# A change to a kernel

A Trainium2 kernel in Tile. Each change is traced through the code before it is run; then its result is given, and at the end why.

## The inputs

From the reference program:

~~~python
D_MODEL = 1024
BATCH = 1
SEQ = 256
DEPTH = 1
HEAD_DIM = 64
ROT_DIM = HEAD_DIM // 4
ROPE_THETA = 500000.0
NORM_EPS = 1e-6
NSA_HEADS = 8
NSA_KV_GROUPS = 2
NSA_GROUP_SIZE = NSA_HEADS // NSA_KV_GROUPS
CMP_BLOCK = 32
CMP_STRIDE = 16
SEL_BLOCK = 64
SEL_TOPN = 16
WINDOW = 512
NSA_Q_CHUNK = 32
MOBA_HEADS = 8
MOBA_BLOCK = 256
MOBA_TOPK = 3
MOBA_Q_CHUNK = 16
D_FF = 4 * D_MODEL
NSA_WIDTH = NSA_HEADS * HEAD_DIM
KV_WIDTH = NSA_KV_GROUPS * HEAD_DIM
MOBA_WIDTH = MOBA_HEADS * HEAD_DIM
OFF_KV = NSA_WIDTH
OFF_GN = OFF_KV + 6 * KV_WIDTH
OFF_M = OFF_GN + 3 * NSA_HEADS
OFF_GM = OFF_M + 3 * MOBA_WIDTH
IN_WIDTH = OFF_GM + 2 * D_MODEL
kernel_name = "hybrid_nsa_moba_gated_block"
_drawn_inputs = setup_inputs
def setup_inputs(seed: int = 0) -> dict:
    key = jax.random.key(seed)
    ks = jax.random.split(key, 17)
    f32 = jnp.float32
    def nrm(k, shape, fan_in):
        return jax.random.normal(k, shape, f32) * (fan_in ** -0.5)
    def gain(k, shape):
        return 1.0 + 0.01 * jax.random.normal(k, shape, f32)
    L = DEPTH
    return {
        "x": jax.random.normal(ks[0], (BATCH, SEQ, D_MODEL), f32),
        "norm1_g": gain(ks[1], (L, D_MODEL)),
        "w_in": nrm(ks[2], (L, D_MODEL, IN_WIDTH), D_MODEL),
        "cmp_pe_k": 0.02 * jax.random.normal(ks[3], (L, CMP_BLOCK, HEAD_DIM), f32),
        "cmp_pe_v": 0.02 * jax.random.normal(ks[4], (L, CMP_BLOCK, HEAD_DIM), f32),
        "cmp_k_w1": nrm(ks[5], (L, CMP_BLOCK * HEAD_DIM, HEAD_DIM), CMP_BLOCK * HEAD_DIM),
        "cmp_k_w2": nrm(ks[6], (L, HEAD_DIM, HEAD_DIM), HEAD_DIM),
        "cmp_v_w1": nrm(ks[7], (L, CMP_BLOCK * HEAD_DIM, HEAD_DIM), CMP_BLOCK * HEAD_DIM),
        "cmp_v_w2": nrm(ks[8], (L, HEAD_DIM, HEAD_DIM), HEAD_DIM),
        "w_up_nsa": nrm(ks[9], (L, NSA_WIDTH, D_MODEL), NSA_WIDTH),
        "w_up_moba": nrm(ks[10], (L, MOBA_WIDTH, D_MODEL), MOBA_WIDTH),
        "w_out": nrm(ks[11], (L, D_MODEL, D_MODEL), D_MODEL),
        "norm2_g": gain(ks[12], (L, D_MODEL)),
        "w_ff1": nrm(ks[13], (L, D_MODEL, D_FF), D_MODEL),
        "w_ff2": nrm(ks[14], (L, D_FF, D_MODEL), D_FF),
        "norm_f_g": gain(ks[15], (D_MODEL,)),
    }
def setup_inputs(seed=0):
    import zlib
    import numpy as np
    out = dict(_drawn_inputs(seed))
    spreads = {}
    factors = {'norm1_g': 8.0, 'cmp_pe_k': 24.138, 'cmp_pe_v': 64.0, 'norm2_g': 32.715, 'norm_f_g': 32.15}
    for name, (base, spread) in spreads.items():
        noise = np.random.default_rng([zlib.crc32(name.encode()), seed]).standard_normal(out[name].shape)
        drawn = base * np.exp(spread * noise) if base else spread * noise
        out[name] = __import__('jax').numpy.asarray(drawn.astype(out[name].dtype))
    for name, factor in factors.items():
        out[name] = (out[name] * factor).astype(out[name].dtype)
    return out
~~~

## The kernel

This version passes the check below. Parts that the changes do not touch are left out, as marked.

~~~python
from contextlib import ExitStack
import concourse.bass as bass
import concourse.tile as tile
from concourse import mybir
from concourse._compat import with_exitstack
from concourse.masks import make_identity
F32 = mybir.dt.float32
F32R = mybir.dt.float32r
AF = mybir.ActivationFunctionType
ALU = mybir.AluOpType
AX = mybir.AxisListType.X
NEG = -3.0e38
NWARM = 14
EPS = 1e-6
NCMP = 15
NSEVEN = 14
CHUNKS = (
    [(s, i, n) for i in range(2) for s, n in (("kva", 1536), ("kvb", 1632))]
    + [(s, i, 2048) for s in ("q", "qm", "km", "vm") for i in range(2)]
    + [("gm", i, 2048) for i in range(8)]
    + [("upn", i, 2048) for i in range(2)]
    + [("upm", i, 2048) for i in range(2)]
# ... lines 23 to 27 left out
NCH = len(CHUNKS)
C_Q, C_QM, C_KM, C_VM, C_GM, C_UPN, C_UPM, C_WOUT, C_FF = (
    4, 6, 8, 10, 12, 20, 22, 24, 28)
K_MASK, K_COS, K_SIN, K_CMP, K_BDK, K_BDV, K_N = 0, 128, 160, 192, 222, 252, 380
S_PE, S_W2, S_N = 0, 32, 160
@with_exitstack
def hybrid_layer(ctx: ExitStack, tc: tile.TileContext, gxd, xr, w, w1c, small, const, gf, out):
    nc = tc.nc
    act, dve, pool, pe = nc.scalar, nc.vector, nc.gpsimd, nc.tensor
    PS = bass.MemoryType.PSUM
    wp = ctx.enter_context(tc.tile_pool(name="wp", bufs=3))
    cp = ctx.enter_context(tc.tile_pool(name="cp", bufs=1))
    ps = ctx.enter_context(tc.tile_pool(name="ps", bufs=1, space=PS))
    at_stack = ExitStack()
    ap_ = at_stack.enter_context(tc.tile_pool(name="att", bufs=1))
    early_stack = ExitStack()
    ps_e = early_stack.enter_context(tc.tile_pool(name="ps_e", bufs=1, space=PS))
    ctx.enter_context(tc.manual_schedule())
    def bank(tag, name):
        return ps.tile([128, 512], F32, name=name, tag=tag)
    turn = {"acc": ["acc0", "acc1"], "tp": ["tp", "yb"]}
    def next_bank(kind):
        t = turn[kind]
        t.append(t.pop(0))
        return bank(t[-1], kind)
    def acc_tile():
        return next_bank("acc")
    def tp_tile():
        return next_bank("tp")
    pools = {}
    def s_tile(x):
        if "s" not in pools:
            early_stack.close()
            pools["s"] = at_stack.enter_context(tc.tile_pool(name="ps_s", bufs=1, space=PS))
        return pools["s"].tile([128, 2, 512], F32, name="S" + "ab"[x])
    raw, hi, lo = {}, {}, {}
    def raw_tile(c):
        raw[c] = wp.tile([128, 2048], F32, name="raw", bufs=4)
    def load_part(c, i, parts, m=1, queue=nc.sync):
        sec, j, n = CHUNKS[c]
        a, b = i * n // parts, (i + m) * n // parts
        queue.dma_start(raw[c][:, a:b], w[sec][j, :, a:b])
    def load(n):
        if n < NCH:
            c = n ^ 1 if C_FF + 4 <= n < C_FF + 2 + 2 * NSEVEN else n
            raw_tile(c)
            load_part(c, 0, 1)
    def split(c, part, parts=2, which=""):
# ... lines 76 to 78 left out
        if c not in hi:
            hi[c] = wp.tile([128, 2048], F32R, name="whi")
            lo[c] = wp.tile([128, 2048], F32R, name="wlo")
        a, b = part * n // parts, (part + 1) * n // parts
        if which != "l":
            act.activation(hi[c][:, a:b], raw[c][:, a:b], AF.Copy)
        if which != "h":
            dve.tensor_tensor(lo[c][:, a:b], raw[c][:, a:b], hi[c][:, a:b].bitcast(F32),
                              op=ALU.subtract)
    ident = cp.tile([128, 128], F32, name="ident")
    mhalf = cp.tile([128, 4], F32, name="mhalf")
    ones = cp.tile([128, 2], F32, name="ones")
    sm = cp.tile([128, S_N], F32, name="sm")
    kc_ = cp.tile([128, K_N], F32, name="kc")
    kE = ap_.tile([128, 2, 16, 32], F32, name="kE")
    raw1 = ap_.tile([128, 64], F32, name="raw1")
    gsum = ap_.tile([128, 32], F32, name="gsum")
    bdk = ap_.tile([128, 32], F32, name="bdk")
    w1 = ap_.tile([128, 2, 16, 64], F32, name="w1", tag="w1")
    xsq = ap_.tile([128, 8, 256], F32, name="xsq", tag="early")
    gx = cp.tile([128, 16 + 2048], F32, name="gx")
    raw_tile(0)
    raw_tile(1)
    def x_part(a, b):
        c0, c1 = (16 + 256 * a if a else 0), 16 + 256 * b
        nc.sync.dma_start(gx[:, c0:c1], gxd[:, c0:c1])
# ... lines 105 to 123 left out
    one = nc.const_aps.tensor(1.0, [128, 160], F32)
    pe.matmul(warm[:, 0:160], one[:, 0:128], one, start=True, stop=True, skip_group_check=True)
    for _ in range(NWARM):
        pe.transpose(warm[:, 0:128], ident, ident)
    dve.tensor_reduce(gsum, ident.rearrange("p (g i) -> p i g", g=4), op=ALU.add, axis=AX)
    pool.memset(ones, 1.0)
    pool.memset(kE[:, :, :, 30:32], 0.0)
    pool.memset(bdk[:, 30:32], 0.0)
    xT = gx[:, 16:].rearrange("p (k q) -> p k q", k=8)
    load(3)
    load(4)
    load(5)
    nc.sync.dma_start(sm, small)
    nc.sync.dma_start(kc_, const)
    g1, g2 = gx[:, 0:8], gx[:, 8:16]
    pe_sb = sm[:, S_PE:S_PE + 32].rearrange("p (s l) -> p s l", s=2)
    w2 = sm[:, S_W2:S_W2 + 128]
    cmask = kc_[:, K_MASK:K_MASK + 128]
    cos = kc_[:, K_COS:K_COS + 32].rearrange("p (t d) -> p t d", t=2)
    sin = kc_[:, K_SIN:K_SIN + 32].rearrange("p (t d) -> p t d", t=2)
    cmpm = kc_[:, K_CMP:K_CMP + 30].rearrange("p (t i) -> p t i", t=2)
    def act_tiles(name):
        return [cp.tile([128, 2048 + e], F32R, name=name + n, tag="act" + n.upper())
                for n, e in (("h", 128), ("l", 16))]
    def act_views(tiles, o):
        return (a[:, o:o + 2048].rearrange("p (k q) -> p k q", k=8) for a in tiles)
    h_tiles = act_tiles("hT")
    hTh, hTl = act_views(h_tiles, 16)
    for kt in range(8):
        act.activation(hTh[:, kt, :], xT[:, kt, :], AF.Copy, scale=g1[:, kt:kt + 1])
        if kt == 0:
            hi[0] = wp.tile([128, 2048], F32R, name="whi")
            lo[0] = wp.tile([128, 2048], F32R, name="wlo")
            dve.tensor_copy(hi[0][:, 0:384], raw[0][:, 0:384])
            split(0, 0, 4, "l")
        dve.scalar_tensor_tensor(hTl[:, kt, :], xT[:, kt, :], g1[:, kt:kt + 1],
                                 hTh[:, kt, :].bitcast(F32), op0=ALU.mult, op1=ALU.subtract)
        if kt:
            split(kt // 4 * 2, kt % 4, 4)
        if kt < 4:
            split(1, kt, 4)
    stat = cp.tile([128, 8], F32, name="stat")
    rstd = cp.tile([128, 2], F32, name="rstd")
    rstd8 = cp.tile([128, 2], F32, name="rstd8")
    def row_squares(i):
        a = slice(2 * i, 2 * i + 2)
        act.activation(xsq[:, a], xT[:, a], AF.Square)
    def row_sums(a, b, n):
        dve.tensor_tensor(xsq[:, a:a + n], xsq[:, a:a + n], xsq[:, b:b + n], op=ALU.add)
    def row_norm():
        tp = tp_tile()
        for t in range(2):
            mm(tp[:, 2 * t:2 * t + 2], xsq[:, 0, t * 128:(t + 1) * 128], ones, True, True)
        dve.tensor_scalar(stat[:, 0:2], tp[:, 0:4:2], 1.0 / 1024, EPS, op0=ALU.mult, op1=ALU.add)
        pool.tensor_tensor(rstd, stat[:, 0:2], mhalf[:, 0:2], op=ALU.pow)
    ev = []
    def at(pos, f, *a):
        ev.append((pos, f, a))
    def run_slot(mms):
        n = len(mms)
        es = sorted(ev, key=lambda e: e[0])
        ev.clear()
        j = 0
# ... lines 187 to 194 left out
    def paired(v):
        return v.rearrange("p (a b) -> p b a", a=2)
    def tok(v, turned=False):
        return v.rearrange("p (m b a) -> p m a b" if turned else "p (m a b) -> p m a b",
                           a=2, b=128)
    def mm(o, l, r, start, stop):
        if len(r.shape) > len(o.shape):
            o = o.rearrange("p (b a) -> p b a", a=2)
        pe.matmul(o, l, r, start=start, stop=stop, skip_group_check=True)
    def mm3(o, lh, ll, rh, rl, first, last):
        return [lambda: mm(o, lh, rh, first, False),
                lambda: mm(o, lh, rl, False, False),
                lambda: mm(o, ll, rh, False, last)]
    def mm3_halves(o, lh, ll, rh, rl, first, last):
        r = mm3(o, lh, ll, rh, rl, first, last)[:int(first)]
        return r + [m for x in range(2)
                    for m in mm3(o[:, 256 * x:256 * x + 256], lh, ll,
                                 *(v[:, 128 * x:128 * x + 128] for v in (rh, rl)),
                                 first, last)[int(first):]]
    def xstat(c, n, accs, kts, ks=range(4), x=None, last=7):
        r = []
        xh, xl = x or (hTh, hTl)
        h, l = hi[c], lo[c]
        order = [(t, k) for t in range(2) for k in ks]
        if c < 6 or c == C_WOUT:
            order.sort(key=lambda e: e[1])
        for t, k in order:
            kt = kts[k]
            if True:
                lh, ll = (a[:, kt, t * 128:(t + 1) * 128] for a in (xh, xl))
                r += mm3(accs[t][:, :n], lh, ll, paired(h[:, k * n:(k + 1) * n]),
                         paired(l[:, k * n:(k + 1) * n]), kt == 0, kt == last)
        return r
    def wstat(o, c, off, nk, ncol, ah, al, ks=None, first=0, last=None):
        r = []
        last = nk - 1 if last is None else last
        for k in (range(nk) if ks is None else ks):
            a = k * ncol + off
            r += mm3(o, hi[c][:, a:a + 128], lo[c][:, a:a + 128], paired(ah[:, k, :]),
                     paired(al[:, k, :]), k == first, k == last)
        return r
    def split_events(c, hs, ls):
        for i in range(2):
            at(hs[i], split, c + 2, i, 2, "h")
        for i in range(2):
            if ls[i] <= 1:
                at(ls[i], split, c + 2, i, 2, "l")
        if ls[1] <= 1:
            at(max(ls) + 0.05, load, c + 6)
    def std_events(c):
        if c == C_QM + 1:
            split_events(c, (0.0, 0.51), (0.3, 0.52))
        elif c == C_VM + 1:
            split_events(c, (0.0, 0.06), (0.09, 0.6))
        elif 9 <= c < 20 and c % 2:
            split_events(c, (0.0, 0.07 if c == 13 else 0.06), (0.09, 0.46))
        elif 9 <= c < 20:
            split_events(c, (0.0, 0.45), (0.3, 0.8 if c > 10 else 0.92))
        else:
            split_events(c, (0.0, 0.45), (0.3, 0.46))
    kva = ap_.tile([128, 2, 128], F32, name="kva")
    kcd = ap_.tile([128, 2, 4, 2, 64], F32, name="kcd")
    kvb = ap_.tile([128, 2, 408], F32, name="kvb")
    vm = ap_.tile([128, 2, 512], F32, name="vm")
    tm = {"kva": kva, "kvb": kvb, "vm": vm}
    def evac_twice(t, acc):
        act.activation(kcd[:, t], acc[:, 0:256].rearrange("p (a d) -> p a d", a=4)[:, :, None, :]
                       .to_broadcast([128, 4, 2, 64]), AF.Copy, scale=rstd[:, t:t + 1])
    def q_scale():
        act.activation(rstd8, rstd, AF.Copy, scale=0.125)
        act.activation(stat[:, 4:6], rstd, AF.Copy, scale=0.5)
    def evac_tm(sec, t, acc, n):
        if sec == "kva":
            acc, n = acc[:, 256:384], 128
        r = rstd8 if sec in ("q", "qm") else rstd
        act.activation(tm[sec][:, t, :], acc[:, :n], AF.Copy, scale=r[:, t:t + 1])
    def rope(z, nh):
        v = z.rearrange("p t (h d) -> p t h d", d=64)
        b = lambda a: a[:, :, None, :].to_broadcast([128, 2, nh, a.shape[-1]])
        tb = ap_.tile([128, 2, 8, 16], F32, name="rope")[:, :, :nh, :]
        for o, i in ((0, 8), (8, 0)):
            dve.tensor_tensor(tb[:, :, :, o:o + 8], v[:, :, :, i:i + 8], b(sin[:, :, o:o + 8]),
                              op=ALU.mult)
        dve.tensor_tensor(v[:, :, :, 0:16], v[:, :, :, 0:16], b(cos), op=ALU.mult)
        dve.tensor_tensor(v[:, :, :, 0:16], v[:, :, :, 0:16], tb, op=ALU.add)
    def transp_heads(src, dst, *parts):
        turn_heads(src, *parts)
        turned_evac(dst, *parts)
    def turn_heads(src, *parts):
        tps = U["turned"] = [tp_tile() for _ in parts]
        for i, tp in zip(parts, tps):
            for j in range(2):
                for t in range(2):
                    pe.transpose(tp[:, j * 256 + t * 128:j * 256 + t * 128 + 128],
                                 src[:, t, (2 * i + j) * 128:(2 * i + j + 1) * 128], ident)
    def turned_evac(dst, *parts):
        for i, tp in zip(parts, U["turned"]):
            heads_evac(tp.rearrange("p (a q) -> p a q", a=2), dst, i)
    def heads_evac(v, dst, i):
        ps = slice(2 * i, 2 * i + 2)
        if not isinstance(dst, tuple):
            if i == 0:
                act.activation(dst[:, ps, :], v, AF.Copy)
            else:
                dve.tensor_copy(dst[:, ps, :], v)
            return
        split_evac(v, tuple(d[:, ps, :] for d in dst))
    def split_evac(v, dst):
        h, l = dst
        act.activation(h, v, AF.Copy)
        dve.tensor_tensor(l, v, h.bitcast(F32), op=ALU.subtract)
    def qk_tiles(name, n):
        return tuple(ap_.tile([128, n, 256], F32R, name=name + x) for x in "hl")
    def transp_k(src, dst):
        tp = tp_tile()
        for t in range(2):
            pe.transpose(tp[:, t * 128:(t + 1) * 128], src[:, t, :], ident)
        split_evac(tp[:, None, 0:256], dst)
    bdv = [ap_.tile([128, 4, 128], F32R, name="bdv" + x) for x in "hl"]
    bdv_sum = xsq[:, 0:2].rearrange("p a (g d) -> p (a g) d", d=128)
    gl = ap_.tile([128, 4, 30], F32, name="gl")
    gates = (ap_.tile([128, 56], F32, name="gates")[:, 0:48]
             .rearrange("p (b q t h) -> p b q t h", b=3, q=4, t=2))
    U = {}
    def cmp_gather():
        tps = [tp_tile() for _ in range(2)]
        for s, tp in enumerate(tps):
            for g in range(2):
                for t in range(2):
                    pe.transpose(tp[:, g * 256 + t * 128:g * 256 + t * 128 + 128],
                                 kcd[:, t, 2 * s + g].rearrange("p a d -> p (a d)"), ident)
            U["kc", s] = tp
    def gather_evac(s):
        tp = U["kc", s]
        for l2 in range(2):
            p0 = l2 * 64
            v = tp[p0:p0 + 64, l2:]
            v = bass.AP(tensor=v.tensor, offset=v.offset,
                        ap=[list(v.ap[0]), [256, 2], [2, 16], [16, 15]])
            o = kE[p0:p0 + 64, s, :, 0:30].rearrange("p l (g i) -> p g l i", g=2)
            dve.tensor_tensor(
                o, v, pe_sb[p0:p0 + 64, s, None, :, None].to_broadcast([64, 2, 16, 15]),
                op=ALU.add)
    def cmp_mlp1():
        tp = tp_tile()
        for l in range(16):
            for s in range(2):
                g = 64 * s + 32 * (l % 2)
                mm(tp[g:g + 32, 0:64], kE[:, s, l, :], w1[:, s, l, :], l < 2, l >= 14)
        act.activation(raw1, tp[:, 0:64], AF.Copy)
    def cmp_sum():
        tp = tp_tile()
        for s in range(2):
            r = slice(s * 64, (s + 1) * 64)
            mm(tp[r, 0:30], raw1[r, :], gsum[r, 0:30], True, True)
        act.activation(gl[:, 0], tp[:, 0:30], AF.Copy)
        dve.tensor_tensor(gl[:, 1], gl[:, 0], gl[:, 0], op=ALU.mult)
        dve.tensor_scalar(gl[:, 1], gl[:, 1], 0.044715, 1.0, op0=ALU.mult, op1=ALU.add)
        dve.tensor_tensor(gl[:, 1], gl[:, 1], gl[:, 0], op=ALU.mult)
        act.activation(gl[:, 2], gl[:, 1], AF.Tanh, scale=0.7978845608028654)
        dve.scalar_tensor_tensor(gl[:, 3], gl[:, 2], 1.0, gl[:, 0], op0=ALU.add, op1=ALU.mult)
    def cmp_mlp2():
        tk = tp_tile()
        mm(tk[:, 0:30], w2[0:64, :], gl[0:64, 3, :], True, True)
        groups = [slice(g * 32, g * 32 + 30) for g in range(4)]
        for r in groups:
            mm(tk[r, 128:256], gl[64:128, 3, :], w2[64:128, :], True, True)
        dve.tensor_tensor(bdk[:, 0:30], tk[:, 0:30], kc_[:, K_BDK:K_BDK + 30], op=ALU.mult)
        for g, r in enumerate(groups):
            dve.tensor_tensor(bdv_sum[r, g, :], tk[r, 128:256], kc_[r, K_BDV:K_BDV + 128],
                              op=ALU.mult)
    def bdv_high():
        act.activation(bdv[0], bdv_sum, AF.Copy)
    def bdv_low():
        dve.tensor_tensor(bdv[1], bdv_sum, bdv[0].bitcast(F32), op=ALU.subtract)
    def gate_evac():
        for t in range(2):
            g = kvb[:, t, 384:408].rearrange("p (b q h) -> p b q h", b=3, q=4)
            act.activation(gates[:, :, :, t, :], g, AF.Tanh, scale=0.5)
        f = gates.rearrange("p b q t h -> p (b q t h)")
        dve.tensor_scalar(f, f, 1.0, 0.5, op0=ALU.add, op1=ALU.mult)
    qT = ap_.tile([128, 4, 256], F32, name="qT", tag="qT")
    qrT, qmT, kmT = (qk_tiles(n, 4) for n in ("qr", "qm", "km"))
    kswT = qk_tiles("ksw", 2)
    pcs = ap_.tile([128, 2, 4, 32], F32, name="pcs")
    pool.memset(pcs[:, :, :, 30:32], 0.0)
    st4 = (ap_.tile([128, 112], F32, name="st4")[:, 0:64]
           .rearrange("p (a b h) -> p a b h", a=4, h=2))
    def cmp_scores():
        tp = ps_e.tile([128, 512], F32, name="kvbacc0")
        for p in range(4):
            mm(tp[32 * p:32 * p + 32, 0:256], bdk, qT[:, p, :], True, True)
        act.activation(kva.rearrange("p t d -> p (t d)"), tp[:, 0:256], AF.Copy)
    def cmp_softmax():
        tp = ps_e.tile([128, 512], F32, name="kvbacc1")
        for t in range(2):
            pe.transpose(tp[:, t * 128:(t + 1) * 128], kva[:, t, :], ident)
        s4 = tp[:, 0:256].rearrange("p (b x) -> p b x", x=32)[:, :, 0:30]
        s4 = s4.rearrange("p b (h i) -> p b h i", h=2)
        s = (pcs.rearrange("p t q x -> p (t q) x")[:, :, 0:30]
             .rearrange("p b (h i) -> p b h i", h=2))
        for t in range(2):
            b = slice(4 * t, 4 * t + 4)
            dve.tensor_tensor(s[:, b], s4[:, b],
                              cmpm[:, t, None, None, :].to_broadcast([128, 4, 2, NCMP]), op=ALU.add)
        each = lambda a: st4[:, a, :, :, None].to_broadcast([128, 8, 2, NCMP])
        dve.tensor_reduce(st4[:, 0], s, op=ALU.max, axis=AX)
        dve.tensor_scalar(st4[:, 0], st4[:, 0], -1.0e30, None, op0=ALU.max)
        dve.tensor_tensor(s, s, each(0), op=ALU.subtract)
        act.activation(s, s, AF.Exp)
        dve.tensor_reduce(st4[:, 1], s, op=ALU.add, axis=AX)
        dve.tensor_scalar(st4[:, 1], st4[:, 1], 1.0e-30, None, op0=ALU.max)
        dve.reciprocal(st4[:, 2], st4[:, 1])
        a, b = (st4[:, i].rearrange("p (t q) h -> p t q h", t=2) for i in (3, 2))
        dve.tensor_tensor(a, b, gates[:, 0].rearrange("p q t h -> p t q h"), op=ALU.mult)
        dve.tensor_tensor(s, s, each(3), op=ALU.mult)
    def cmp_probs_t():
        tp = tp_tile()
        for t in range(2):
            pe.transpose(tp[:, t * 128:(t + 1) * 128],
                         pcs[:, t].rearrange("p q x -> p (q x)"), ident)
        U["pcT"] = ap_.tile([128, 4, 256], F32R, name="pcT", tag="qT")[:, 0:2]
        split_evac(tp[:, 0:256], (U["pcT"][:, 0], U["pcT"][:, 1]))
    yTh, yTl = {}, {}
    def y_tiles(m, **kw):
        for y, x in ((yTh, "h"), (yTl, "l")):
            y[m] = ap_.tile([128, 4, 256], F32R, name=f"yT{x}{m}", **kw)
    y_tiles("n")
    PAIRS = [[("n", p, 1), ("n", p, 2)] for p in range(4)] + [
        [("m", p, 0), ("m", p + 1, 0)] for p in (0, 2)]
    def s_views(d, t):
        S = U[d]["S"][1 - t]
        n = 128 + 128 * t
        return S[:, :, 0:2 * n].rearrange("p j (x k) -> p j x k", x=2)
    def d_scores(d):
        U[d] = {"S": [s_tile(x) for x in range(2)], "P": ap_.tile([128, 4, 384], F32, name="P"),
                "st": ap_.tile([128, 4, 8], F32, name="ust", bufs=2)}
        rows = [slice(j * 64, (j + 1) * 64) for j in range(2)]
        kind, p, _ = PAIRS[d][0]
        if kind == "n":
            for t, n in ((1, 256), (0, 128)):
                S = s_views(d, t)
                for i, (a, b_) in enumerate(((0, 0), (0, 1), (1, 0))):
                    for j, r in enumerate(rows):
                        mm(S[:, j], qrT[a][r, p, t * 128:(t + 1) * 128], kswT[b_][r, :, 0:n],
                           i == 0, i == 2)
            return
        for x in range(2):
            for i, (a, b_) in enumerate(((0, 0), (0, 1), (1, 0))):
                for t, n in ((1, 256), (0, 128)):
                    for j, r in enumerate(rows):
                        mm(s_views(d, t)[:, j, x], qmT[a][r, p + x, t * 128:(t + 1) * 128],
                           kmT[b_][r, p + x, 0:n], i == 0, i == 2)
    def d_max(d):
        st = U[d]["st"]
        for t in (1, 0):
            S = s_views(d, t)
            v = S[:, :, :, 128 * t:128 * t + 128]
            dve.tensor_tensor(v, v, cmask[:, None, None, :].to_broadcast([128, 2, 2, 128]),
                              op=ALU.add)
            o = st[:, 1, 4 * t:4 * t + 4].rearrange("p (x j) -> p j x", x=2)
            dve.tensor_reduce(o, S, op=ALU.max, axis=AX, negate=True)
    def d_exp(d, t):
        S, st, P = s_views(d, t), U[d]["st"], U[d]["P"]
        a, b = ((0, 128), (128, 384))[t]
        for x in range(2):
            for j in range(2):
                i = t * 4 + 2 * x + j
                act.activation(P[:, 2 * x + j, a:b], S[:, j, x], AF.Exp,
                               bias=st[:, 1, i:i + 1], accum_out=st[:, 2, i:i + 1])
    def d_norm(d):
        st, P = U[d]["st"], U[d]["P"]
        dve.tensor_scalar(st[:, 2], st[:, 2], 1.0e-30, None, op0=ALU.max)
        dve.reciprocal(st[:, 3], st[:, 2])
        kind, p, _ = PAIRS[d][0]
        if kind == "n":
            v = st[:, 3].rearrange("p (t x h) -> p x t h", t=2, x=2)
            dve.tensor_tensor(v, v, gates[:, 1:3, p], op=ALU.mult)
        for t, a, c in ((0, 0, 128), (1, 128, 384)):
            v = P[:, :, a:c]
            dve.tensor_tensor(v, v, st[:, 3, 4 * t:4 * t + 4, None].to_broadcast([128, 4, c - a]),
                              op=ALU.mult)
    def d_turn(d):
        S, P = U[d]["S"], U[d]["P"]
        U[d]["PT"] = ap_.tile([128, 4, 384], F32, name="PT")
        for t, cs in ((1, (128, 256)), (0, (0,))):
            T = s_views(d, t)
            for j in range(2):
                for x in range(2):
                    for c in cs:
                        o = c % 256 if t == 0 else c - 128
                        pe.transpose(T[:, j, x, o:o + 128], P[:, 2 * x + j, c:c + 128], ident)
        if d == 0:
            U["y"] = bank("yb", "yb").rearrange("p (a q) -> p a q", a=2)
    def d_turned(d):
        v = U[d]["PT"].rearrange("p (x j) k -> p j x k", x=2)
        act.activation(v[:, :, :, 128:384], s_views(d, 1), AF.Copy)
        dve.tensor_copy(v[:, :, :, 0:128], s_views(d, 0))
    def d_trans(d):
        d_turn(d)
        d_turned(d)
    def d_cmp(d):
        kind, p, _ = PAIRS[d][0]
        if kind == "n":
            for m in mm3(U["y"][:, p % 2], bdv[0][:, p], bdv[1][:, p], U["pcT"][:, 0],
                         U["pcT"][:, 1], True, False):
                m()
    def d_pv(d):
        PT = U[d]["PT"]
        for x, (kind, p, b) in enumerate(PAIRS[d]):
            y = U["y"][:, p % 2]
            for t, n0 in ((0, 0), (1, 128)):
                for j in range(2):
# ... lines 508 to 511 left out
                    rhs = PT[:, 2 * x + j, 0:256] if t == 0 else PT[:, 2 * x + j, 256:384]
                    mm(y[j * 64:(j + 1) * 64, n0:256], v, rhs,
                       t == 0 and kind == "m", t == 1 and (kind == "m" or b == 2))
    def d_yevac(d):
        kind, p, _ = PAIRS[d][0]
        n = 1 if kind == "n" else 2
        y = U["y"][:, p % 2:p % 2 + n]
        if kind not in yTh:
            y_tiles(kind, tag="qtm", bufs=2)
        h, l = yTh[kind][:, p:p + n, :], yTl[kind][:, p:p + n, :]
        act.activation(h, y, AF.Copy)
        dve.tensor_tensor(l, y, h.bitcast(F32), op=ALU.subtract)
    def unit_events(s):
        d = (s - 9) // 2
# ... lines 526 to 548 left out
    second = [ps_e.tile([128, 512], F32, name=f"kvbacc{t}") for t in range(2)]
# ... lines 550 to 585 left out
    run_slot(xstat(3, 408, second, range(4, 8)))
    groups = [("q", C_Q), ("qm", C_QM), ("km", C_KM), ("vm", C_VM)]
    n = 512
    for sec, c0 in groups:
        if sec in ("q", "qm", "km"):
            tm[sec] = ap_.tile([128, 2, 512], F32, name="qtm", bufs=2)
        if sec == "q":
            accs = [ps_e.tile([128, 512], F32, name=f"{sec}acc{t}") for t in range(2)]
        else:
            accs = [acc_tile(), acc_tile()]
        for i in range(2):
            c = c0 + i
            if c == 4:
                at(0.0, pool.memset, bdv_sum, 0.0)
                for t in range(2):
                    at(0.0, evac_tm, "kvb", t, second[t], 408)
# ... lines 602 to 646 left out
            run_slot(xstat(c, n, accs, range(4 * i, 4 * i + 4)))
    def two_blocks(c, ah, al, late=8, whole=None):
        if late < 8:
            outs = [acc_tile()[:, 0:256] for _ in range(2)]
            whole = None
            order = [range(late), range(late, 8)]
        else:
# ... lines 654 to 661 left out
    sgs = [ap_.tile([128, 2, 1024], F32, name="sga", tag="early")]
    def gm_tanh(g, t, acc):
        if g == 2 and t == 0:
            sgs.append(ap_.tile([128, 2, 1024], F32, name="sgb", tag="w1"))
        v = sgs[g // 2][:, t, 512 * (g % 2):512 * (g % 2) + 512]
        act.activation(v, acc, AF.Tanh, scale=stat[:, 4 + t:5 + t])
# ... lines 668 to 685 left out
    def up_views(i, t):
        return [v[:, t, 512 * i:512 * i + 512] for v in sgs]
    def upn_evac(i, t, acc):
        v = up_views(i, t)[0]
        dve.scalar_tensor_tensor(v, v, 1.0, acc, op0=ALU.add, op1=ALU.mult)
    def upm_evac(i, t, acc):
        va, vb = up_views(i, t)
        dve.scalar_tensor_tensor(vb, vb, 1.0, acc, op0=ALU.add, op1=ALU.mult)
        dve.tensor_tensor(va, va, vb, op=ALU.add)
    def mix_turn(i):
        T = U["mix", i] = s_tile(i)
        for x in range(2):
            for m in range(2):
                for t in range(2):
                    a = (4 * i + 2 * x + m) * 128
                    pe.transpose(T[:, x, m * 256 + t * 128:m * 256 + t * 128 + 128],
                                 sgs[0][:, t, a:a + 128], ident)
    def mix_views(i, x):
        k = 4 * i + 2 * x
        return [U["mix", i][:, x]] + [v[:, k:k + 2].rearrange("p k q -> p (k q)")
                                      for v in (mxh, mxl)]
    def mix_high(i, x):
        T, h, _ = mix_views(i, x)
        act.activation(h, T, AF.Copy, scale=0.5)
    def mix_low(i, x):
        T, h, l = mix_views(i, x)
        dve.scalar_tensor_tensor(l, T, 0.5, h.bitcast(F32), op0=ALU.mult, op1=ALU.subtract)
    for sec, c0, kind, evac in (("upn", C_UPN, "n", upn_evac), ("upm", C_UPM, "m", upm_evac)):
        for i in range(2):
# ... lines 715 to 734 left out
    FB = {}
    xg = gx[:, 16:].rearrange("p (t d) -> p t d", t=2)
    def open_ff():
        at_stack.close()
        FB["p"] = ctx.enter_context(tc.tile_pool(name="ff", bufs=1))
        FB["o"] = ctx.enter_context(tc.tile_pool(name="ps_o", bufs=1, space=PS))
        p = FB["p"]
        p.tile([128, 96], F32, name="gap")
        FB["h2h"] = p.tile([128, 8, 256], F32R, name="h2h")
        FB["h2l"] = p.tile([128, 8, 256], F32R, name="h2l")
        p.tile([128, 16], F32, name="gap2")
        FB["gfb"] = p.tile([128, 1024], F32, name="gfb")
        FB["x1"] = p.tile([128, 2, 1024], F32, name="x1")
        FB["scr"] = p.tile([128, 1024], F32, name="fscr")
        FB["fst"] = p.tile([128, 64], F32, name="fst")
    def gamma_rows(j):
        r = slice(32 * j, 32 * j + 32)
        pool.dma_start(FB["gfb"][r], gf[None, :].to_broadcast([32, 1024]))
    def x1_add(h, t, acc):
        x, v = (a[:, t, 512 * h:512 * h + 512] for a in (xg, FB["x1"]))
        for s in (slice(0, 256), slice(256, 512)) if h and t else (slice(0, 512),):
            dve.tensor_tensor(v[:, s], x[:, s], acc[:, s], op=ALU.add)
    def x1_turn(h):
        for k2 in (2 * h, 2 * h + 1):
            T = U["x1T", k2] = o_bank(k2).rearrange("p (m q) -> p m q", m=2)
            for m in range(2):
                for t in range(2):
                    a = (2 * k2 + m) * 128
                    pe.transpose(T[:, m, t * 128:(t + 1) * 128], FB["x1"][:, t, a:a + 128], ident)
    def h2_high(h):
        for k in range(4 * h, 4 * h + 4):
            act.activation(FB["h2h"][:, k, :], U["x1T", k // 2][:, k % 2], AF.Copy,
                           scale=g2[:, k:k + 1])
    def h2_low(h):
        for k in range(4 * h, 4 * h + 4):
            dve.scalar_tensor_tensor(FB["h2l"][:, k, :], U["x1T", k // 2][:, k % 2],
                                     g2[:, k:k + 1], FB["h2h"][:, k, :].bitcast(F32),
                                     op0=ALU.mult, op1=ALU.subtract)
    def lo_late(pos, c):
        for k in range(2):
            at(pos, split, c + 2, k, 2, "l")
        at(pos + 0.01, load, c + 6)
    def o_bank(k):
        return FB["o"].tile([128, 512], F32, name=f"o{k}")
# ... lines 779 to 811 left out
        run_slot(xstat(c, 512, accs, range(4 * (i % 2), 4 * (i % 2) + 4), x=(mxh, mxl)))
    A = {}
    def squares(i, outs, whole):
        r = FB["p"].tile([128, 2, 256], F32, name="ur", bufs=2)
        aq = FB["p"].tile([128, 8, 128], F32, name="aq", bufs=2)
        A[i] = [aq]
        if whole is None:
            for m in range(2):
                act.activation(r[:, m], outs[m], AF.Relu)
        else:
            act.activation(r.rearrange("p a q -> p (a q)"), whole, AF.Relu)
        act.activation(aq[:, 0:4].rearrange("p (m a) b -> p m a b", a=2),
                       tok(r.rearrange("p m q -> p (m q)"), True), AF.Square)
    def act_parts(i, which):
        a, b = (1, 8) if i < NSEVEN else (0, 4)
        aq = A[i][0]
        if which == "h":
            if i == 0:
                FB["p"].tile([128, 64], F32, name="gap3")
            if i == 15:
                A[i] += [FB["p"].tile([128, 4, 128], F32R, name=n + "z", tag=n, bufs=2)
                         for n in ("sh", "sl")]
            else:
                A[i] += [FB["p"].tile([128, 7, 128], F32R, name=n, bufs=2) for n in ("ah", "al")]
            act.activation(A[i][1][:, 0:b - a], aq[:, a:b], AF.Copy)
        else:
            dve.tensor_tensor(A[i][2][:, 0:b - a], aq[:, a:b], A[i][1][:, 0:b - a].bitcast(F32),
                              op=ALU.subtract)
    def rstd2():
        fst = FB["fst"]
        for t in range(2):
            act.activation(FB["scr"], FB["x1"][:, t, :], AF.Square, accum_out=fst[:, t:t + 1])
        dve.tensor_scalar(fst[:, 2:4], fst[:, 0:2], 1.0 / 1024, EPS, op0=ALU.mult, op1=ALU.add)
        dve.reciprocal(fst[:, 4:6], fst[:, 2:4])
        dve.tensor_scalar(fst[:, 6:7], fst[:, 5:6], 1.0 / 32, None, op0=ALU.mult)
    W, singles = {}, {}
    def seven(c):
        return c < NCH and CHUNKS[c][0] == "ff2" and CHUNKS[c][1] < NSEVEN
    def sums(c):
        b = raw[c].rearrange("p (b n) -> p b n", b=4)
        T = W[c]
        aq = A[CHUNKS[c][1]][0]
        dve.tensor_tensor(T[:, 0], b[:, 1], b[:, 0], op=ALU.add)
        dve.tensor_tensor(aq[:, 4:6], aq[:, 1:3], aq[:, 0, None, :].to_broadcast([128, 2, 128]),
                          op=ALU.subtract)
        dve.tensor_tensor(T[:, 2], b[:, 3], T[:, 0], op=ALU.add)
        dve.tensor_tensor(aq[:, 6], aq[:, 1], aq[:, 5], op=ALU.add)
        dve.tensor_tensor(T[:, 3], b[:, 2], T[:, 2], op=ALU.add)
        dve.tensor_tensor(aq[:, 7], aq[:, 3], aq[:, 6], op=ALU.subtract)
    def wt_tile(shape, dtype, name, i):
        if i % 3 == 2:
            return cp.tile(shape, dtype, name=name + "c", tag="actH")
        return FB["p"].tile(shape, dtype, name=name, tag="wt", bufs=2)
    def sum_load(i):
        if i < NSEVEN:
            T = W[C_FF + 3 + 2 * i] = wt_tile([128, 4, 512], F32, "wt", i)
            pool.dma_start(T[:, 1], w["ff2"][i, :, 1536:2048])
            pool.dma_start(T[:, 1], w["ff2"][i, :, 0:512], accum_op=ALU.add)
    def w_singles(c, which):
        v = raw[c][:, 512:2048]
        if which == "h":
            singles[c] = [FB["p"].tile([128, 1536], F32R, name=n, tag=n, bufs=2)
                          for n in ("sh", "sl")]
            act.activation(singles[c][0], v, AF.Copy)
        else:
            dve.tensor_tensor(singles[c][1], v, singles[c][0].bitcast(F32), op=ALU.subtract)
    def w_parts(c, which):
        v = W[c].rearrange("p b n -> p (b n)")
        if which == "h":
            hi[c] = wp.tile([128, 2048], F32R, name="whi")
            lo[c] = wp.tile([128, 2048], F32R, name="wlo")
            act.activation(hi[c], v, AF.Copy)
        else:
            dve.tensor_tensor(lo[c], v, hi[c].bitcast(F32), op=ALU.subtract)
    SEVEN = (("1", 0, 0), ("7", 3, 4), ("5", 4, 3), ("6", 5, 5), ("2", 2, 1), ("3", 6, 2),
             ("4", 1, 6))
    P = {}
    def seven_mms(i, c):
        r = []
        _, ah, al = A[i]
        last = i == NSEVEN - 1
        for name, ka, kb in (SEVEN[k] for k in ((0, 3, 2, 1, 4, 5, 6) if last else range(7))):
            if kb < 3:
                h, l = (paired(x[:, kb * 512:(kb + 1) * 512]) for x in singles[c])
            else:
                h, l = (paired(x[c][:, (kb - 3) * 512:(kb - 2) * 512]) for x in (hi, lo))
            f = mm3_halves if name == SEVEN[-1][0] and not last else mm3
            r += f(P[name], ah[:, ka], al[:, ka], h, l, i == 0, last)
        return r
    def combine(step):
# ... lines 902 to 904 left out
        def into(t, s, y):
            dve.scalar_tensor_tensor(x1[:, t, s], y, fst[:, 4 + t:5 + t], x1[:, t, s],
                                     op0=ALU.mult, op1=ALU.add)
        if step == 0:
            act.activation(u, P["6"], AF.Copy)
            into(1, lo_, P["1"])
            dve.tensor_tensor(u, P["1"], u, op=ALU.subtract)
        elif step == 1:
            dve.scalar_tensor_tensor(v, u, -1.0, P["5"], op0=ALU.mult, op1=ALU.subtract)
            dve.tensor_tensor(u, u, P["7"], op=ALU.add)
            into(0, lo_, u)
        else:
            into(1, hi_, v)
            dve.tensor_tensor(v, v, P["7"], op=ALU.subtract)
            into(0, hi_, v)
    PARTS = {0: [(0, 0, 512), (0, 512, 512)], 1: [(1, 0, 512), (1, 512, 512)]}
    LAST = [(1, 512, 256), (1, 768, 256)]
    order = PARTS[0] + PARTS[1]
    ops = {}
    def ff2_mms(i, c, p):
        t, c0, n = p
        _, ah, al = A[i]
        r = []
        for k in range(2):
            a = ((1, 0), (2, 3))[k][c0 // 512] * 512
            b = slice(c0 % 512 // 2, (c0 % 512 + n) // 2)
            h, l = (paired(x[c][:, a:a + 512])[:, b] for x in (hi, lo))
            r += mm3(ops[p][:, 0:n], ah[:, 2 * k + t], al[:, 2 * k + t], h, l,
                     k == 0 and p == order[1] and i == NSEVEN,
                     k == 1 and i == 15)
        return r
    def slot_events(c):
        if seven(c + 2):
            if c + 2 == C_FF + 3:
                at(0.1, w_singles, c + 2, "h")
                at(0.12, sums, c + 2)
                at(0.15, w_parts, c + 2, "h")
                at(0.2, w_singles, c + 2, "l")
                at(0.3, load, c + 6)
                at(0.35, w_parts, c + 2, "l")
                at(0.36, sum_load, 3)
            else:
                at(0.01, w_parts, c + 2, "h")
                at(0.1, w_parts, c + 2, "l")
                at(0.11, sum_load, CHUNKS[c + 2][1] + 3)
                at(0.4, act_parts, CHUNKS[c + 2][1], "h")
                at(0.6, act_parts, CHUNKS[c + 2][1], "l")
        elif c + 2 < NCH - 1:
            if c == C_FF + 2:
                at(0.03, act_parts, 0, "h")
                at(0.07, act_parts, 0, "l")
            if c < C_FF + 2:
                if c == C_FF:
                    at(0.05, split, c + 2, 0, 2, "h")
                    at(0.06, split, c + 2, 0, 2, "l")
                    at(0.3, split, c + 2, 1, 2, "h")
                    at(0.31, split, c + 2, 1, 2, "l")
                else:
                    at(0.05, split, c + 2, 0, 1, "h")
                    at(0.46, split, c + 2, 0, 1, "l")
                at(0.51, load, c + 6)
            else:
                if seven(c + 3):
                    at(0.05, w_singles, c + 3, "h")
                    at(0.06, sums, c + 3)
                    at(0.3, w_singles, c + 3, "l")
                    at(0.31, load, c + 6)
                at(0.08, split, c + 2, 0, 1, "h")
                at(0.46, split, c + 2, 0, 1, "l")
                at(0.51, load, c + 6 + seven(c + 3))
        if c == NCH - 4:
            hi[c + 3], lo[c + 3] = (wt_tile([128, 2048], F32R, n, i)
                                    for n, i in (("whz", 14), ("wlz", 15)))
            at(0.55, split, c + 3, 0, 1)
        if c == NCH - 5:
            at(0.75, act_parts, 14, "h")
            at(0.76, act_parts, 14, "l")
    fst, x1, scr = None, None, None
    for i in range(3):
        sum_load(i)
    for c in range(C_FF, NCH - 2):
        sec, i, _ = CHUNKS[c]
        if c == C_FF:
            at(0.01, x1_add, 1, 1, accs[1])
            at(0.2, x1_turn, 1)
            at(0.21, h2_high, 1)
            at(0.22, h2_low, 1)
        slot_events(c)
        for f, a in prev:
            at(0.02, f, *a)
        prev = []
        if sec == "ff1":
            if i == 0:
                turn["acc"] = ["acc1", "tp"]
            elif i == 1:
                turn["acc"] = ["yb"]
            mms, outs, whole = two_blocks(c, FB["h2h"], FB["h2l"], 8 if i else 4)
            turn["acc"] = ["acc0"]
            run_slot(mms)
            prev = [(squares, (i, outs, whole))]
        elif i < NSEVEN:
            if i == 0:
                P.update({n: o_bank(k) for k, n in enumerate("1756")})
# ... lines 1008 to 1024 left out
    def final_a(p, j):
# ... lines 1026 to 1029 left out
        if p == LAST[1]:
            act.activation(scr[:, s], y, AF.Square, scale=fst[:, 6:7], accum_out=last_sum)
            return
        dve.scalar_tensor_tensor(x, y, fst[:, 4 + t:5 + t], x1[:, t, s], op0=ALU.mult,
                                 op1=ALU.add)
        if p == LAST[0]:
            dve.tensor_tensor_reduce(scr[:, s], x, x, 1.0 / 1024, 0.0, ALU.mult, ALU.add,
                                     st[:, j:j + 1])
            two_sums(1)
        else:
            act.activation(scr[:, s], x, AF.Square, scale=1.0 / 32, accum_out=st[:, j:j + 1])
        dve.tensor_tensor(xg[:, t, s], x, FB["gfb"][:, s], op=ALU.mult)
    def two_sums(t):
        st = fst[:, 8 + 6 * t:14 + 6 * t]
        dve.scalar_tensor_tensor(st[:, 3:4], st[:, 0:1], EPS, st[:, 1:2], op0=ALU.add,
                                 op1=ALU.add)
    def final_pow(t):
        st = fst[:, 8 + 6 * t:14 + 6 * t]
        if t:
            act.activation(st[:, 5:6], last_sum, AF.Sqrt, bias=st[:, 3:4])
            dve.reciprocal(st[:, 4:5], st[:, 5:6])
        else:
            pool.tensor_tensor(st[:, 4:5], st[:, 3:4], mhalf[:, 0:1], op=ALU.pow)
    def final_b(t, parts):
        st = fst[:, 8 + 6 * t:14 + 6 * t]
        rows = out[t * 128:(t + 1) * 128, :]
        sends = []
        for a, b, eng in parts:
# ... lines 1058 to 1060 left out
            elif t and a >= 768:
                dve.scalar_tensor_tensor(v, ops[LAST[1]][:, 0:256], st[:, 4:5], v, op0=ALU.mult,
                                         op1=ALU.mult)
            else:
                dve.tensor_scalar(v, v, st[:, 4:5], None, op0=ALU.mult)
            sends.append((nc.scalar if eng == 2 else nc.sync, rows[:, a:b], v))
            if eng < 2:
# ... lines 1068 to 1070 left out
    def last_gamma():
        act.activation(xg[:, 1, 768:1024], FB["gfb"][:, 768:1024], AF.Copy, scale=fst[:, 5:6])
        act.activation(fst[:, 7:8], fst[:, 3:4], AF.Sqrt)
    def first_part():
        dve.scalar_tensor_tensor(ops[LAST[1]][:, 0:256], x1[:, 1, 768:1024], fst[:, 3:4],
                                 whole[:, 256:512], op0=ALU.mult, op1=ALU.add)
    last_sum = o_bank(0)[:, 0:1]
    at(0.0, last_gamma)
# ... lines 1079 to 1092 left out
def _blocks(a, rows, cols):
    R, C = a.shape
    a = a.reshape(R // rows, rows // 128, 128, C // cols, cols)
    a = a.transpose(3, 0, 2, 1, 4)
    return a.reshape(-1, 128, rows // 128 * cols)
def _halves(a, n):
    s = a.shape
    return a.reshape(-1, n // 2, 2).swapaxes(1, 2).reshape(s)
def _layout(np, inp):
# ... lines 1102 to 1133 left out
    cols = [np.asarray(inp[n])[0].reshape(16, 128).T for n in ("cmp_pe_k", "cmp_pe_v")]
    w2 = np.concatenate([np.asarray(inp[n])[0] for n in ("cmp_k_w2", "cmp_v_w2")], 0)
    cols += [w2, w2]
    small = np.concatenate(cols, 1)
    t = np.arange(256)
    inv = (500000.0 ** (-np.arange(0, 16, 2) / 16.0)).astype(f)
    ang = (t.astype(f)[:, None] * inv[None, :]).astype(np.float64)
    cos, sin = np.cos(ang).astype(f), np.sin(ang).astype(f)
    rows = lambda a: a.reshape(2, 128, -1).transpose(1, 0, 2).reshape(128, -1)
    r = np.arange(128)
    con = np.zeros((128, K_N), f)
    con[:, K_MASK:K_MASK + 128] = np.where(r[None, :] <= r[:, None], 0.0, NEG)
    con[:, K_COS:K_COS + 32] = rows(np.concatenate([cos, cos], 1))
    con[:, K_SIN:K_SIN + 32] = rows(np.concatenate([-sin, sin], 1))
    end = np.arange(NCMP) * 16 + 31
    con[:, K_CMP:K_CMP + 30] = rows(np.where(end[None, :] <= t[:, None], 0.0, NEG).astype(f))
    con[:, K_BDK:K_BDK + 30] = 0.5 * (r[:, None] // 64 == np.arange(30)[None, :] // 15)
    con[:, K_BDV:K_BDV + 128] = 0.5 * (r[:, None] % 32 // 15 == r[None, :] // 64)
    return ({k: c(v) for k, v in d.items()}, c(w1), c(small), con,
            c(np.asarray(inp["norm_f_g"])), c(gx),
            c(rows(np.asarray(inp["x"])[0])))
def kernel(**inputs):
# ... lines 1156 to 1161 left out
    def ext(name, a):
        arrays[f"in_{name}_dram"] = a
        return nc.dram_tensor(f"in_{name}_dram", a.shape, F32, kind="ExternalInput").ap()
    aps = {k: ext(k, v) for k, v in w.items()}
    args = [ext("gx", gx), ext("xr", xr), aps, ext("w1", w1), ext("small", small), ext("const", con), ext("gf", gf)]
    out = nc.dram_tensor("out_0_dram", (256, 1024), F32, kind="ExternalOutput").ap()
# ... lines 1168 to 1172 left out
~~~

## The check

Each version is built for the chip and then run in the instruction-level simulator with its race detector on. The run must end, and the outputs must be finite and agree with the reference within bounds. A version can fail by a data race, a semaphore race, a deadlock, NaN or inf, wrong values, a read of memory that it has not written, or a refusal by the build. The simulator fills memory that was never written with NaN and refuses most reads of bytes that still belong to an earlier tile. Tile gives a tile its slot at its first write; tiles of one tag take their slots in the order in which the code first writes them, while other ready work may be reordered; a deadlock over slots is found when the kernel is built.

## Change 1, to the kernel above

~~~diff
--- before.py
+++ after.py
@@ -312,7 +312,8 @@
         split_evac(tp[:, None, 0:256], dst)
     bdv = [ap_.tile([128, 4, 128], F32R, name="bdv" + x) for x in "hl"]
     bdv_sum = xsq[:, 0:2].rearrange("p a (g d) -> p (a g) d", d=128)
-    gl = ap_.tile([128, 4, 30], F32, name="gl")
+    gl4 = ap_.tile([128, 4, 32], F32, name="gl4")
+    pool.memset(gl4[:, :, 30:32], 0.0)
     gates = (ap_.tile([128, 56], F32, name="gates")[:, 0:48]
              .rearrange("p (b q t h) -> p b q t h", b=3, q=4, t=2))
     U = {}
@@ -347,21 +348,23 @@
         for s in range(2):
             r = slice(s * 64, (s + 1) * 64)
             mm(tp[r, 0:30], raw1[r, :], gsum[r, 0:30], True, True)
+        gl = pcs[:, 0, 0:3, 0:30]
         act.activation(gl[:, 0], tp[:, 0:30], AF.Copy)
         dve.tensor_tensor(gl[:, 1], gl[:, 0], gl[:, 0], op=ALU.mult)
         dve.tensor_scalar(gl[:, 1], gl[:, 1], 0.044715, 1.0, op0=ALU.mult, op1=ALU.add)
         dve.tensor_tensor(gl[:, 1], gl[:, 1], gl[:, 0], op=ALU.mult)
         act.activation(gl[:, 2], gl[:, 1], AF.Tanh, scale=0.7978845608028654)
-        dve.scalar_tensor_tensor(gl[:, 3], gl[:, 2], 1.0, gl[:, 0], op0=ALU.add, op1=ALU.mult)
+        each = lambda i: gl[:, i, None, :].to_broadcast([128, 4, 30])
+        dve.scalar_tensor_tensor(gl4[:, :, 0:30], each(2), 1.0, each(0), op0=ALU.add, op1=ALU.mult)
     def cmp_mlp2():
         tk = tp_tile()
-        mm(tk[:, 0:30], w2[0:64, :], gl[0:64, 3, :], True, True)
+        mm(tk[:, 0:30], w2[0:64, :], gl4[0:64, 0, 0:30], True, True)
         groups = [slice(g * 32, g * 32 + 30) for g in range(4)]
-        for r in groups:
-            mm(tk[r, 128:256], gl[64:128, 3, :], w2[64:128, :], True, True)
+        tv = tp_tile()
+        mm(tv[:, 0:128], gl4[64:128].rearrange("p g i -> p (g i)"), w2[64:128, :], True, True)
         dve.tensor_tensor(bdk[:, 0:30], tk[:, 0:30], kc_[:, K_BDK:K_BDK + 30], op=ALU.mult)
         for g, r in enumerate(groups):
-            dve.tensor_tensor(bdv_sum[r, g, :], tk[r, 128:256], kc_[r, K_BDV:K_BDV + 128],
+            dve.tensor_tensor(bdv_sum[r, g, :], tv[r, 0:128], kc_[r, K_BDV:K_BDV + 128],
                               op=ALU.mult)
     def bdv_high():
         act.activation(bdv[0], bdv_sum, AF.Copy)
@@ -847,17 +850,19 @@
     W, singles = {}, {}
     def seven(c):
         return c < NCH and CHUNKS[c][0] == "ff2" and CHUNKS[c][1] < NSEVEN
-    def sums(c):
+    def sums(c, part=3):
         b = raw[c].rearrange("p (b n) -> p b n", b=4)
         T = W[c]
         aq = A[CHUNKS[c][1]][0]
-        dve.tensor_tensor(T[:, 0], b[:, 1], b[:, 0], op=ALU.add)
-        dve.tensor_tensor(aq[:, 4:6], aq[:, 1:3], aq[:, 0, None, :].to_broadcast([128, 2, 128]),
-                          op=ALU.subtract)
-        dve.tensor_tensor(T[:, 2], b[:, 3], T[:, 0], op=ALU.add)
-        dve.tensor_tensor(aq[:, 6], aq[:, 1], aq[:, 5], op=ALU.add)
-        dve.tensor_tensor(T[:, 3], b[:, 2], T[:, 2], op=ALU.add)
-        dve.tensor_tensor(aq[:, 7], aq[:, 3], aq[:, 6], op=ALU.subtract)
+        if part & 1:
+            dve.tensor_tensor(T[:, 0], b[:, 1], b[:, 0], op=ALU.add)
+            dve.tensor_tensor(aq[:, 4:6], aq[:, 1:3], aq[:, 0, None, :].to_broadcast([128, 2, 128]),
+                              op=ALU.subtract)
+        if part & 2:
+            dve.tensor_tensor(T[:, 2], b[:, 3], T[:, 0], op=ALU.add)
+            dve.tensor_tensor(aq[:, 6], aq[:, 1], aq[:, 5], op=ALU.add)
+            dve.tensor_tensor(T[:, 3], b[:, 2], T[:, 2], op=ALU.add)
+            dve.tensor_tensor(aq[:, 7], aq[:, 3], aq[:, 6], op=ALU.subtract)
     def wt_tile(shape, dtype, name, i):
         if i % 3 == 2:
             return cp.tile(shape, dtype, name=name + "c", tag="actH")
@@ -966,7 +971,8 @@
             else:
                 if seven(c + 3):
                     at(0.05, w_singles, c + 3, "h")
-                    at(0.06, sums, c + 3)
+                    at(0.06, sums, c + 3, 1)
+                    at(0.075, sums, c + 3, 2)
                     at(0.3, w_singles, c + 3, "l")
                     at(0.31, load, c + 6)
                 at(0.08, split, c + 2, 0, 1, "h")
~~~

### Trace

1. The diff, hunk by hunk.
- Hunk 1: the tile `gl` [128, 4, 30] goes. `gl4` [128, 4, 32] fp32 comes in pool `att`, and a GpSimd memset zeroes its columns 30:32.
- Hunk 2, `cmp_sum`: `gl` becomes a view `pcs[:, 0, 0:3, 0:30]`. The last DVE op writes four broadcast copies into `gl4[:, :, 0:30]`.
- Hunk 2, `cmp_mlp2`: the key matmul reads `gl4[0:64, 0, 0:30]`. Four matmuls into `tk[r, 128:256]` become one into a second PSUM tile, `tv[:, 0:128]`, from `tp_tile()`. The four DVE products read `tv`.
- Hunk 3: `sums` gains `part`; bit 1 covers the first two ops and bit 2 the last four.
- Hunk 4: the event `sums` at 0.06 becomes part 1 at 0.06 and part 2 at 0.075.

2. SBUF space. `gl` held 120 fp32, or 480 bytes per partition. `gl4` holds 128 fp32, or 512 bytes. The growth is at most 32 bytes, and the pool total cannot be formed from the printed lines. The memset writes SBUF from GpSimd, which is legal, and the shape matches `pool.memset(pcs[:, :, :, 30:32], 0.0)`.

3. Is `gl4` fully written before it is read? The memset writes columns 30:32 of all four rows on 128 partitions. `scalar_tensor_tensor(gl4[:, :, 0:30], ...)` writes columns 0:30 on 128 partitions. The value matmul reads `gl4[64:128]` as 128 columns, every one of them covered by these two writes. Tile orders the matmul after both writers, because all three name the same tile.

4. Is the name `pcs` bound when `cmp_sum` runs? It is assigned further down, in `pcs = ap_.tile([128, 2, 4, 32], F32, name="pcs")`, but `cmp_sum` is a closure and is called later. The first printed `run_slot` comes after all these definitions. The calls of `cmp_sum`, `cmp_mlp2` and `cmp_softmax` sit in lines 550 to 585 or 602 to 646, which are left out.

5. Do the scratch writes into `pcs` spoil it? `gl[:, 0]`, `gl[:, 1]` and `gl[:, 2]` are `pcs[:, 0, 0, 0:30]`, `pcs[:, 0, 1, 0:30]` and `pcs[:, 0, 2, 0:30]`. Each is written before it is read: ACT Copy first, then `gl0*gl0`, then Tanh. The zero padding at 30:32 is outside the view. In `cmp_softmax`, `dve.tensor_tensor(s[:, b], s4[:, b], cmpm...)` overwrites blocks 0:4 and 4:8, columns 0:30, without reading `s`. The data flow fixes the order: `cmp_sum` gives `gl4`, `cmp_mlp2` gives `bdk`, `cmp_scores` reads `bdk`, and `cmp_softmax` follows. The scratch values are therefore dead before the overwrite, and that write-after-read lies inside one tile.

6. Is the broadcast op legal? `each(i)` has the shape [128, 4, 30] with steps (row, 0, 1). The output `gl4[:, :, 0:30]` is [128, 4, 30] with steps (row, 32, 1). Each operand has a partition dimension and two free dimensions. Both inputs are in SBUF and start at partition 0. The Trainium skill, "VectorE: DVE Perf Modes", states that the back end refuses such an instruction when its SBUF inputs start at different partitions, and that the hang needs inputs in different quadrants; neither condition holds. The value is (tanh + 1) * x, as before, in four copies.

7. The value matmul by hand. The stationary operand is [K = 64 on partitions 64:128, M = 128] and the moving operand `w2[64:128, :]` is [64, 128]; both start at partition 64. The output is [128, 128] fp32, 512 bytes per partition, inside one bank, with start and stop set. Output row g*32 + i equals `gl4[64:128, g, i]` contracted with `w2`. For g = 0 the rows 0:30 hold what the old matmul wrote, for g = 2 the rows 64:94, and for g = 3 the rows 96:126. Rows 30, 31, 62, 63 and so on are zero. The reader takes `tv[r, 0:128]` with r = 32g : 32g + 30, so the values equal the old `tk[r, 128:256]`.

8. Can the two matmuls collide? The key matmul uses array rows 0:64 and the value matmul uses rows 64:128. The Trainium skill, "PSUM — Partial Sum Buffer", warns that two TensorE writes from different row tiles of one tiling mode into one bank and quadrant collide. `next_bank` rotates `["tp", "yb"]`, so `tk` and `tv` get different tags and different banks. The line `tv = tp_tile()` removes that exposure.

9. What does the extra `tp_tile()` do to slots? Pool `ps` has `bufs=1`, so each of `tp` and `yb` has one slot. `cmp_mlp2` now takes both. `tk` needs the earlier tile of its tag released, as before. `tv` needs the tile issued just before `tk` released. Every printed user evacuates within its own function, except two: `cmp_gather` with `gather_evac`, and `turn_heads` with `turned_evac`. The tiles of `cmp_gather` are read before `cmp_mlp1`, since `kE` feeds it. A separated `turn_heads` and `turned_evac` pair around `cmp_mlp2` would wait on a later read. With two parts such a pair would already block `tk` in the passing code. With one part it would matter, and the event lists that decide this are left out.

10. What of the flipped parity? While `turn["tp"]` holds both tags, every later `tp_tile()` swaps between `tp` and `yb`. `d_turn(0)` takes `U["y"] = bank("yb", "yb")`, which stays live through all attention units. A `tp_tile()` that lands on `yb` in that span would deadlock at build. The printed users after `cmp_mlp2` are `transp_heads`, `transp_k` and `cmp_probs_t`. Units start at s = 9 by `d = (s - 9) // 2`, after the q, qm and km chunks, and `mix_turn` uses `s_tile`. `d_cmp` reads `U["pcT"]` into `U["y"]`, so `cmp_probs_t` precedes the first write of that tile. Whether the `km` transposes precede it is decided in left-out lines; the printed lines show no overlap.

11. The split of `sums`. Part 1 writes `T[:, 0]` and `aq[:, 4:6]`. Part 2 reads `T[:, 0]`, `aq[:, 5]` and then its own results. `sorted(ev, key=lambda e: e[0])` puts 0.06 before 0.075, so part 1 precedes part 2. No printed event lies between them, and the six DVE ops keep their old order. `load` of c + 6 at 0.31 still follows the last read of `raw`. The call `at(0.12, sums, c + 2)` uses the default 3 and runs all six ops.

12. Weighing. The values are unchanged by steps 5, 7 and 11, and no unwritten byte is read by step 3. The riskiest new access is the 128-column read of `gl4[64:128]`, closed by `pool.memset(gl4[:, :, 30:32], 0.0)` together with the broadcast write. The remaining doubt is a slot deadlock from the shifted `tp`/`yb` rotation, which rests on left-out lines and is not shown by any printed one. The version is expected to pass.

Verdict before the run: it passes the check (chance of passing: 80 in 100).

### Result

The version passed the check. It also gave the right result on a Trainium2 chip.

## Why change 1 passed

A near version failed with a data race:

~~~text
PsumBankConflict: PSUM bank conflict (core 0): PE WRITE(tp_520) and the earlier PE WRITE(tp_520) both use PSUM bank 3, partitions 0-31, and nothing orders them: the earlier instruction is PE instruction #209 and engine PE is only synchronized with PE instructions through #194. PSUM collision: two Tensor Engine matmuls from different row tiles (stationary operands at SBUF partitions 0 and 64, tiling mode 64x128) write the same PSUM bank quadrant (partitions 0-127 and 0-127) without ordering. The PE array runs different row tiles of one tiling mode concurrently; on trn2 this is NRT error 1004 (PSUM_COLLISION) at 4 or more fp32 columns per matmul and silently wrong sums at 1-2 columns.
[cut]
~~~

From that version to this one:

~~~diff
--- before.py
+++ after.py
@@ -361,8 +361,9 @@
         mm(tk[:, 0:30], w2[0:64, :], gl4[0:64, 0, 0:30], True, True)
         groups = [slice(g * 32, g * 32 + 30) for g in range(4)]
-        mm(tk[:, 128:256], gl4[64:128].rearrange("p g i -> p (g i)"), w2[64:128, :], True, True)
+        tv = tp_tile()
+        mm(tv[:, 0:128], gl4[64:128].rearrange("p g i -> p (g i)"), w2[64:128, :], True, True)
         dve.tensor_tensor(bdk[:, 0:30], tk[:, 0:30], kc_[:, K_BDK:K_BDK + 30], op=ALU.mult)
         for g, r in enumerate(groups):
-            dve.tensor_tensor(bdv_sum[r, g, :], tk[r, 128:256], kc_[r, K_BDV:K_BDV + 128],
+            dve.tensor_tensor(bdv_sum[r, g, :], tv[r, 0:128], kc_[r, K_BDV:K_BDV + 128],
                               op=ALU.mult)
     def bdv_high():
~~~

The change could most easily have broken at the merged value matmul in `cmp_mlp2`. The key matmul takes `w2[0:64, :]` as its stationary operand, the value matmul takes `gl4[64:128]`, so they use different row tiles. The Trainium skill, "PSUM — Partial Sum Buffer", states that two TensorE writes from different row tiles of one tiling mode into one bank and quadrant collide unless software orders them. The line `tv = tp_tile()` keeps them apart: `next_bank` rotates `["tp", "yb"]`, so `tk` and `tv` carry different tags and lie in different banks.

The near version wrote `tk[:, 128:256]` instead. Its message names two PE writes to `tp_520`, bank 3, with stationary operands at partitions 0 and 64 in tiling mode 64x128, likely `mm(tk[:, 0:30], ...)` and `mm(tk[:, 128:256], ...)`. Disjoint columns did not help, which agrees with the skill page.

The original kernel also wrote `tk[r, 128:256]` from partitions 64:128 into the bank of `tk`. Those matmuls had 30 output partitions against 128 for the key matmul, so likely a different tiling mode; the message limits the concurrency to row tiles of one mode. The merge made both outputs 128 partitions wide.

The memset of `gl4[:, :, 30:32]` covers the padding that the 128-column read includes.

The trace in hindsight. The forecast was right. Step 8 decided it: it found the two row tiles and closed the collision with `tv = tp_tile()`, the line that the near version lacks. One statement in step 11 is false: it says that no printed event lies between the two parts of `sums`, but at c == C_FF + 2 the line `at(0.07, act_parts, 0, "l")` falls between 0.06 and 0.075. That event works on the tiles of `A[0]`, while `sums` there writes those of `A[1]`, so it does no harm. Step 10 also puts the start of the units after the km chunks; if `s` counts chunks, s = 9 is the second km chunk itself, since C_KM is 8. Step 12 ranked the `gl4[64:128]` read as riskiest, while the near run points to the shared bank. Step 8 did not explain why the original's `tk[r, 128:256]` writes were safe. Steps 4, 9 and 10 rested on left-out event lists. The pass settles them: the shifted `tp`/`yb` rotation caused no slot deadlock at build. It also settles the space doubt of step 2, 480 to 512 bytes.

To carry over. When a change merges or reshapes matmuls whose stationary operands start at different partitions, check whether two of them now write one PSUM bank and quadrant from different row tiles with the same tile shape. Different columns of the bank do not separate them; separate banks do.
